# A change to a kernel

A Trainium2 kernel in raw Bass. Each change is traced through the code before it is run; then its result is given, and at the end why.

## The inputs

From the reference program:

~~~python
D_MODEL = 1024
BATCH = 1
SEQ = 1024
DEPTH = 2
DEC_BATCH = 8
DEC_SEQ = 8
PAST_LEN = 8192
PAGE_SIZE = 128
N_EVEN = (DEPTH + 1) // 2
N_ODD = DEPTH // 2
HEAD_DIM = 64
SB_HEADS = 8
SB_WIDTH = SB_HEADS * HEAD_DIM
SB_BLOCK = 128
SSM_WIDTH = D_MODEL // 2
SSM_GROUP = 16
SSM_GROUPS = SSM_WIDTH // SSM_GROUP
SSM_STATE = 64
DIL_PATTERNS = ((128, 1), (512, 4), (2048, 16))
DIL_HEADS = 4
DIL_WIDTH = DIL_HEADS * HEAD_DIM
DIL_BLOCK = 128
ML_HEADS = 4
ML_HEAD_DIM = 128
ML_WIDTH = ML_HEADS * ML_HEAD_DIM
ML_CHUNK = 64
D_FF = 4 * D_MODEL
ROPE_THETA = 10000.0
LN_EPS = 1e-5
DN_ALPHA = (2 * DEPTH) ** 0.25
DN_BETA = (8 * DEPTH) ** -0.25
EVEN_IN = 3 * SB_WIDTH + SSM_WIDTH
EVEN_OUT = SB_WIDTH + SSM_WIDTH
ODD_IN = 3 * len(DIL_PATTERNS) * DIL_WIDTH + 4 * ML_WIDTH + 2 * ML_HEADS
ODD_OUT = DIL_WIDTH + ML_WIDTH
kernel_name = "hybrid_sb_s5_dilated_mlstm_step"
~~~

The reference program's inputs, by name, type and shape:

~~~text
x_prompt: float32 [1, 1024, 1024]
x_sample: float32 [8, 8, 1024]
cache_sb_kv: float32 [1, 640, 128, 2, 8, 64]
state_ssm: float32 [1, 8, 2, 32, 64]
cache_dil0_kv: float32 [1, 8, 128, 2, 4, 64]
cache_dil1_kv: float32 [1, 8, 512, 2, 4, 64]
cache_dil2_kv: float32 [1, 8, 2048, 2, 4, 64]
state_mlstm_c: float32 [1, 8, 4, 128, 128]
state_mlstm_n: float32 [1, 8, 4, 128]
state_mlstm_m: float32 [1, 8, 4]
page_table: int32 [8, 64]
w_in_even: float32 [1, 1024, 2048]
w_out_even: float32 [1, 1024, 1024]
sb_bias: float32 [1, 8]
ssm_lambda_re: float32 [1, 32, 64]
ssm_lambda_im: float32 [1, 32, 64]
ssm_log_dt: float32 [1, 32]
ssm_b_re: float32 [1, 32, 64, 16]
ssm_b_im: float32 [1, 32, 64, 16]
ssm_c_re: float32 [1, 32, 16, 64]
ssm_c_im: float32 [1, 32, 16, 64]
ssm_d: float32 [1, 32, 16]
ssm_w_glu: float32 [1, 512, 512]
w_in_odd: float32 [1, 1024, 4360]
w_out_odd: float32 [1, 768, 1024]
mlstm_b_if: float32 [1, 2, 4]
ln_mix_g: float32 [2, 1024]
ln_mix_b: float32 [2, 1024]
ln_ffn_g: float32 [2, 1024]
ln_ffn_b: float32 [2, 1024]
ffn_w1: float32 [2, 1024, 4096]
ffn_w2: float32 [2, 4096, 1024]
~~~

## The kernel

This version passes the check below. Parts that the changes do not touch are left out, as marked.

~~~python
from contextlib import ExitStack
import numpy as np
import concourse.bass as bass
import concourse.mybir as mybir
F32 = mybir.dt.float32
I32 = mybir.dt.int32
F32R = mybir.dt.float32r
ALU = mybir.AluOpType
ACT = mybir.ActivationFunctionType
AX = mybir.AxisListType
P = 128
SEQ = 1024
# ... lines 13 to 93 left out
def turn_and_project(K, T, xH, xL, qT_at, uT_at):
    nc, io = K.nc, K.io
    w_in = io["w_in_even"][0].rearrange("(k p) n -> p k n", p=P)
    RING, PIECES, NB = 4, 4, 6
    PK = KD // PIECES
    with ExitStack() as ctx:
# ... lines 100 to 146 left out
        def low_tile(v, t):
            r = rows_of(t)
            for h in range(2):
                f, cols = slice(4 * h, 4 * h + 4), slice(t * P, t * P + r)
                v.wait_ge(x_high, 2 * t + h + 1)
                v.tensor_tensor(xL[:, f, cols], turn_b[h][:, :, 0:r], xH[:, f, cols].bitcast(F32), ALU.subtract).then_inc(x_low, 1)
# ... lines 153 to 278 left out
def stick_prompt(K, T, I, space):
# ... lines 280 to 284 left out
    with ExitStack() as ctx:
# ... lines 286 to 301 left out
        with nc.Block() as block:
# ... lines 303 to 404 left out
            def _(a):
                def shares(k):
# ... lines 407 to 409 left out
                    for hh in range(2):
# ... lines 411 to 413 left out
                        ins = a.activation(l[:, u % LS, n0:n1], zp[k % 2][hh][:, 0:n1 - n0], ACT.Sigmoid, bias=less[:, h:h + 1], scale=-HD ** -0.5)
                        if n1 == ke:
                            ins.then_inc(left, 1)
                    for hh in range(2):
# ... lines 418 to 420 left out
                        a.activation(z[u % ZS][:, n0:n1], zp[k % 2][hh][:, 0:n1 - n0], ACT.Sigmoid, bias=bias[:, h:h + 1], scale=HD ** -0.5).then_inc(read, 1)
# ... lines 422 to 492 left out
def stick_sample(K, T, I, factors):
    nc, io = K.nc, K.io
    with ExitStack() as ctx:
# ... lines 496 to 511 left out
        S = {n: K.sem("ss_" + n) for n in (
            "set", "qbd", "zn", "dve", "wn", "wnt", "wntc", "pvn", "newacc", "k_turned", "logits",
            "share", "kept", "summed", "weights", "w_turned", "wT_ready", "pv_done", "om", "sel", "out", "znc", "nkept", "nsh")}
# ... lines 515 to 517 left out
        with nc.Block() as block:
# ... lines 519 to 696 left out
            def _(a):
# ... lines 698 to 703 left out
                def shares(g):
# ... lines 705 to 707 left out
                    a.activation(l[:, g % 3, 0:2 * PAGE], zb[g % 2][:, 0:2 * PAGE], ACT.Sigmoid, bias=less[:, :], scale=-HD ** -0.5).then_inc(S["kept"], 1)
                    if g >= 2:
                        a.wait_ge(S["weights"], g - 1)
                    a.activation(z[:, g % 2, :], zb[g % 2][:, 0:2 * PAGE], ACT.Sigmoid, bias=bias[:, :], scale=HD ** -0.5).then_inc(S["share"], 1)
# ... lines 712 to 720 left out
                a.activation(flat(ln_[:, :, :]), flat(zn[:, :, :]), ACT.Sigmoid, bias=less[:, :], scale=-HD ** -0.5).then_inc(S["nkept"], 1)
                a.wait_ge(S["nkept"], 1)
                a.activation(flat(zn[:, :, :]), flat(zn[:, :, :]), ACT.Sigmoid, bias=bias[:, :], scale=HD ** -0.5).then_inc(S["nsh"], 1)
# ... lines 724 to 735 left out
SG, SC, SS = 32, 16, 64
SJ = SG * SS // P
# ... lines 738 to 744 left out
LC = DS
# ... lines 746 to 769 left out
class SpaceFactors:
    def __init__(self, K, I, ctx):
        self.K, self.I = K, I
# ... lines 773 to 782 left out
    def scalar(self, a):
# ... lines 784 to 789 left out
        a.activation(m8, lrdt, ACT.Exp, scale=float(LC)).then_inc(self.mag_set, 1)
# ... lines 791 to 795 left out
    def vector(self, v):
# ... lines 797 to 860 left out
        while m < LC:
            er, ei = pw[:, 0, 1:m + 1, :], pw[:, 1, 1:m + 1, :]
            lr_, li_ = (pw[:, r, m:m + 1, :].to_broadcast([P, m, SJ]) for r in range(2))
            parts = [small[:, n * 4 * SJ:n * 4 * SJ + m * SJ].rearrange("p (t j) -> p t j", j=SJ) for n in range(4)]
            for part, x, y in zip(parts, (er, ei, er, ei), (lr_, li_, li_, lr_)):
# ... lines 866 to 874 left out
        while m < NCH:
            nj = min(SJ, QUARTER * NCH // m)
            for j in range(0, SJ, nj):
                js = slice(j, j + nj)
                er, ei = E[:, 0, js, 0:m], E[:, 1, js, 0:m]
                lr_, li_ = (E[:, r, js, m - 1:m].to_broadcast([P, nj, m]) for r in range(2))
                ta, tb_ = (q[:, 0:nj * m].rearrange("p (j m) -> p j m", j=nj) for q in (ea, eb))
                beside(v.tensor_tensor(ta, er, lr_, ALU.mult))
# ... lines 883 to 885 left out
                beside(v.tensor_tensor(ta, er, li_, ALU.mult))
# ... lines 887 to 890 left out
def state_space(K, T, I, F):
# ... lines 892 to 894 left out
    with ExitStack() as ctx:
# ... lines 896 to 910 left out
        W = LC * SJ * SC
# ... lines 912 to 919 left out
        S = {n: K.sem("s5_" + n) for n in ("h0ld", "cld", "padz", "kz", "caz", "own", "wr", "wi",
                                           "cturn", "cS", "hturn", "h0", "wturn", "bT", "kd", "KT", "xd", "xc", "cat", "ca",
                                           "rin", "pin", "scan", "pback", "Hset", "Hn", "yd", "yc", "lastr", "fin", "fturn", "osem", "sto")}
        pw, bb, m8, E = F.pw, F.bb, F.m8, F.E
        halves = [(SS * a, slice(SC * a, SC * a + SC)) for a in range(2)]
        with nc.Block() as block:
# ... lines 926 to 950 left out
            def _(a):
                def clear(dst, sem):
                    zero = K.ident[:, 0:1].to_broadcast([P, dst.shape[1]])
                    a.activation(dst, zero, ACT.Copy, scale=0.0).then_inc(sem, 1)
# ... lines 955 to 957 left out
                for r in range(2):
                    a.wait_ge(S["cturn"], r + 1)
                    for lo, cols in halves:
                        src = tb[r][lo:lo + SS, :].rearrange("p (j c) -> p j c", c=2 * SC)[:, :, cols]
                        for dst in (cS[lo:lo + SS, r], cpad[lo:lo + SS, r, :, cols]):
                            a.activation(dst, src, ACT.Copy, scale=1.0 if r == 0 else -1.0).then_inc(S["cS"], 1)
# ... lines 964 to 966 left out
                a.activation(h0[:, 1], src[:, 1], ACT.Copy, scale=-1.0).then_inc(S["h0"], 1)
# ... lines 968 to 985 left out
            def _(v):
# ... lines 987 to 996 left out
                for r, (x, y, op, sem) in enumerate(((0, 1, ALU.subtract, S["wr"]), (1, 0, ALU.add, S["wi"]))):
                    beside(v.tensor_tensor(wide(wa), ap(0), ba(x), ALU.mult))
                    tt(wide(wb_), ap(1), ba(y), ALU.mult)
                    for lo, cols in halves:
                        step(v.tensor_tensor(pad[lo:lo + SS, r, :, :, cols], wide(wa)[lo:lo + SS], wide(wb_)[lo:lo + SS], op))
                    v.sem_inc(sem, 1)
                def output_weights():
# ... lines 1004 to 1008 left out
                    for r, op in enumerate((ALU.add, ALU.subtract)):
                        beside(v.tensor_tensor(wide(ca), cc(0), ap1(r), ALU.mult))
                        tt(wide(cb), cc(1), ap1(1 - r), ALU.mult)
                        for lo, cols in halves:
                            beside(v.tensor_tensor(CA[lo:lo + SS, r, :, :, cols], wide(ca)[lo:lo + SS], wide(cb)[lo:lo + SS], op))
# ... lines 1014 to 1017 left out
                def forward(q):
                    js = slice(QUARTER * q, QUARTER * (q + 1))
                    er, ei = E[:, 0, js, :], E[:, 1, js, :]
# ... lines 1021 to 1025 left out
                    beside(v.tensor_tensor(quarter(pa), xr, er, ALU.mult))
# ... lines 1027 to 1029 left out
                    beside(v.tensor_tensor(quarter(gi_), xi, er, ALU.mult))
# ... lines 1031 to 1040 left out
                def back(q):
                    js = slice(QUARTER * q, QUARTER * (q + 1))
                    er, ei = E[:, 0, js, :], E[:, 1, js, :]
                    gr_, gi_ = (quarter(G[q % 2][:, r, :]) for r in range(2))
                    beside(v.tensor_tensor(quarter(pa), gr_, er, ALU.mult))
# ... lines 1046 to 1050 left out
                    tt(quarter(pb), gi_, er, ALU.mult)
# ... lines 1052 to 1179 left out
def gate_and_project(K, T, ahead):
# ... lines 1181 to 1183 left out
    with ExitStack() as ctx:
# ... lines 1185 to 1192 left out
        with nc.Block() as block:
# ... lines 1194 to 1221 left out
            def _(a):
                for s in range(NG):
                    a.wait_ge(cubic, s + 1)
                    c = sq[:, :, tokens(s)]
                    a.activation(c, c, ACT.Sigmoid, scale=float(GELU_A * GELU_B)).then_inc(sig, 1)
# ... lines 1227 to 1243 left out
def project_and_norm(K, tag, weights, kt, residual, gain, bias, high_part, low, ahead, given=None, high_w=None):
    nc, io = K.nc, K.io
    LAG = 2
    with ExitStack() as ctx:
# ... lines 1248 to 1260 left out
        with nc.Block() as block:
# ... lines 1262 to 1329 left out
            def _(v):
                step = Chain(v, steps)
                def add(t):
# ... lines 1333 to 1339 left out
                    for c in range(2):
                        cols = slice(c * 512, (c + 1) * 512)
                        v.wait_ge(done, 2 * t + c + 1)
                        v.scalar_tensor_tensor(K.x[0:r, t, cols], K.x[0:r, t, cols], ALPHA, out_b[(2 * t + c) % 4][0:r, :],
                                               ALU.mult, ALU.add).then_inc(added, 1)
                        v.wait_ge(added, 2 * t + c + 1)
                        v.bn_stats(stats[0:r, t, c, :], K.x[0:r, t, cols]).then_inc(steps, 1)
# ... lines 1347 to 1361 left out
                def split_low(t):
                    r = rows_of(t)
                    for h in range(2):
                        v.wait_ge(high, 2 * t + h + 1)
                        f, cols = slice(4 * h, 4 * h + 4), slice(t * P, t * P + r)
                        v.tensor_tensor(low[:, f, cols], turn_b[(2 * t + h) % 4][:, :, 0:r], high_part[:, f, cols].bitcast(F32),
# ... lines 1368 to 1437 left out
def unit_of_up(pe, bank, u, w_high, w_low, xH, xL):
    (n0, nn), fs = THIRDS[u // KF], slice(u % KF * P, (u % KF + 1) * P)
    for k in range(KD):
        x_high, x_low = xH[:, k, n0:n0 + nn], xL[:, k, n0:n0 + nn]
        for n, (w, x) in enumerate(((w_high, x_high), (w_high, x_low), (w_low, x_high))):
            mm = pe.matmul(bank[:, 0:nn], w[:, k, fs], x, start=(k == 0 and n == 0), stop=(k == KD - 1 and n == 2))
    return mm
def feed_forward(K, tag, layer, xH, xL, first_w1, gain, bias, rows, ahead=None):
# ... lines 1446 to 1448 left out
    UP, DOWN = KF * 3, 2 * TT
    flat = lambda ap: ap.rearrange("p a b -> p (a b)")
    HSLOTS = 3
    with ExitStack() as ctx:
# ... lines 1453 to 1468 left out
        dn_b = [ctx.enter_context(nc.psum_tensor(f"{tag}_d{i}", [P, 512], F32)) for i in range(4)]
# ... lines 1470 to 1496 left out
        with nc.Block() as block:
# ... lines 1498 to 1535 left out
            def _(pe):
# ... lines 1537 to 1550 left out
                def go_down(i, c):
# ... lines 1552 to 1554 left out
                    for u in range(DOWN):
                        ts, cs = slice(u // 2 * P, (u // 2 + 1) * P), slice(u % 2 * 512, (u % 2 + 1) * 512)
                        pe.wait_ge(added, count(i, c, DOWN, u + 1))
                        bank = dn_b[(c * DOWN + u) % 4]
                        if u < DOWN - 2:
                            mm = products(bank[:, :], [((hh[:, s, k, ts], hl[:, s, k, ts]), (w2h[:, k, cs], w2l[:, k, cs])) for k in range(KF)])
                        else:
                            for n, (k, w) in enumerate((k, w) for k in range(KF) for w in (w2h, w2l)):
                                mm = pe.matmul(bank[:, :], hh[:, s, k, ts], w[:, k, cs], start=(n == 0), stop=(n == 2 * KF - 1))
                        mm.then_inc(down, 1)
                def part_of_sum(u, s):
                    high_w, low_w = ((w2h, w2l), (last_w2h, last_w2l))[s]
                    ts, cs = slice(u // 2 * P, (u // 2 + 1) * P), slice(u % 2 * 512, (u % 2 + 1) * 512)
                    bank = dn_b[u % 4]
                    if u >= DOWN - 2 and s == 0:
                        pe.matmul(bank[0:NSMP, :], K.ident[NSMP:P, NSMP:P], K.x[NSMP:P, TT - 1, cs], start=True, stop=False)
                    for k in range(KF):
                        if u < DOWN - 2:
                            out, high, low = bank[:, :], hh[:, s, k, ts], hl[:, s, k, ts]
                        else:
                            out, high, low = bank[0:NSMP, :], hh[:, s, k, SEQ:NT], hh[:, s, k, NT:NTP]
# ... lines 1576 to 1614 left out
            def _(a):
# ... lines 1616 to 1651 left out
                def keep_turned(t):
                    r = rows_of(t)
                    for q in range(2 if t < LATE else 1):
                        n = 2 * t + q
                        a.wait_ge(turned, n + 1)
                        for f in range(4):
                            k = 4 * q + f
                            ins = a.activation(turned_to(t, k), up_b[n % 4][:, f * P:f * P + r], ACT.Identity,
                                               bias=gcol[:, 1, k:k + 1], scale=gcol[:, 0, k:k + 1])
# ... lines 1661 to 1663 left out
                for t in range(TT + LAG):
                    if t < TT:
# ... lines 1666 to 1669 left out
                        a.activation(K.x[0:r, t, :], K.x[0:r, t, :], ACT.Identity, bias=shift[0:r, t:t + 1],
                                     scale=rstd[0:r, t:t + 1]).then_inc(normed, 1)
# ... lines 1672 to 1776 left out
DILH = 4
# ... lines 1778 to 1941 left out
def dilated_both(K, G, g, weights, ahead):
# ... lines 1943 to 1949 left out
    before = [tile_tokens(g - 1, t).start >= tile_step(g - 1) for t in range(NTL)]
    with ExitStack() as ctx:
# ... lines 1952 to 1959 left out
        z, pT = sb("z", [P, 2, DILH, 2 * P]), sb("pT", [P, 2, DILH, 2 * P])
# ... lines 1961 to 1968 left out
        mask_ld, logits, z_ready, m_ready, exps, probs, lse_ready, w_turned, pT_ready, out_done, o_copied, l_turned, l_copied, dv, lg = (
            K.sem(tag + n) for n in ("mld", "lgt", "z", "m", "e", "p", "lse", "t", "pT", "o", "oc", "lt", "lc", "dv", "lg"))
# ... lines 1971 to 1988 left out
        with nc.Block() as block:
# ... lines 1990 to 2006 left out
            def _(pe):
# ... lines 2008 to 2059 left out
                def values(u):
# ... lines 2061 to 2063 left out
                    for h in range(DILH):
                        lo = HD * (h % 2)
                        for kb in kbs:
                            mm = pe.matmul(o_b[lo:lo + HD, h // 2, :], pvd[:, u - 1 + kb, h * HD:(h + 1) * HD],
                                           pT[:, u % 2, slot(h), kb * P:(kb + 1) * P], start=(kb == kbs[0]), stop=(kb == 1))
# ... lines 2069 to 2086 left out
            def _(v):
# ... lines 2088 to 2110 left out
                def scale(u):
# ... lines 2112 to 2132 left out
                for t in range(TT):
# ... lines 2134 to 2138 left out
                    if t < NTL:
                        scale(t)
# ... lines 2141 to 2158 left out
            def _(a):
# ... lines 2160 to 2177 left out
                def keep_weights(u, half):
# ... lines 2179 to 2182 left out
                    a.activation(pT[:, u % 2, 2 * half:2 * half + 2, lo:], pt_b[:, :, lo:], ACT.Copy).then_inc(pT_ready, 1)
# ... lines 2184 to 2216 left out
def keys_of_third(pe, bank, w, at, xT, n):
    n0, nn = THIRDS[n]
    for k in range(KD):
        mm = pe.matmul(bank[:, 0:nn], w[:, k, at:at + P], xT[:, k, n0:n0 + nn], start=(k == 0), stop=(k == KD - 1))
    return mm
DECAYED = 3 + 1 + 3 + 1 + 2 + 3
def last_prompt_and_rows(K, G, weights, next_weights, first_keys):
# ... lines 2224 to 2226 left out
    NTL, ZN = SEQ // P, 3
# ... lines 2228 to 2230 left out
    Mrow, cols, wold = G["Mrow"], G["cols"], G["wold"]
    with ExitStack() as ctx:
        sb = lambda name, shape: ctx.enter_context(nc.sbuf_tensor(tag + name, shape, F32))
        ps = lambda name, shape: ctx.enter_context(nc.psum_tensor(f"{tag}ps_{name}", shape, F32))
        z, pT = sb("z", [P, ZN, DILH, 2 * P]), sb("pT", [P, 2, DILH, 2 * P])
# ... lines 2236 to 2240 left out
        mask_ld, logits, z_ready, m_ready, exps, probs, lse_ready, w_turned, pT_ready, out_done, o_copied, l_turned, l_copied, own, lg = (
            K.sem(tag + n) for n in ("mld", "lgt", "z", "m", "e", "p", "lse", "t", "pT", "o", "oc", "lt", "lc", "dv", "lg"))
# ... lines 2243 to 2249 left out
        gs, before, end_m, ends, one, m_out, wo = (row(n, [MH, NSMP]) for n in ("gs", "bf", "em", "ends", "one", "mo", "wo"))
# ... lines 2251 to 2258 left out
        with nc.Block() as block:
# ... lines 2260 to 2279 left out
            def _(pe):
# ... lines 2281 to 2302 left out
                def values(u):
# ... lines 2304 to 2306 left out
                    for h in range(DILH):
                        lo = HD * (h % 2)
                        for kb in kbs:
                            mm = pe.matmul(o_b[lo:lo + HD, h // 2, :], vd[:, u - 1 + kb, h * HD:(h + 1) * HD],
                                           pT[:, u % 2, slot(h), kb * P:(kb + 1) * P], start=(kb == kbs[0]), stop=(kb == 1))
# ... lines 2312 to 2352 left out
            def _(v):
# ... lines 2354 to 2366 left out
                def scale(u):
# ... lines 2368 to 2415 left out
                def keep_columns():
                    v.wait_ge(pe_s, 4)
                    for b in range(3):
                        nt = min(4, TT - 4 * b)
                        for t in range(nt):
                            r = rows_of(4 * b + t)
                            step(v.tensor_copy(cols[0:r, 4 * b + t, :, :],
                                               banks[b][0:r, t * P:(t + 1) * P].rearrange("p (q r) -> p q r", r=32)[:, :, 0:MH]))
                    step(v.tensor_copy(wold[:, :, :], banks[3][:, 0:MH * NE].rearrange("p (h n) -> p h n", h=MH)))
# ... lines 2425 to 2430 left out
                for t in range(NTL + 1):
                    if t < NTL:
                        centre(t)
                    if t >= 1:
                        scale(t - 1)
# ... lines 2436 to 2439 left out
            def _(a):
                load_exp_and_ln(nc)
                def keep_weights(u, half):
# ... lines 2443 to 2446 left out
                    a.activation(pT[:, u % 2, 2 * half:2 * half + 2, lo:], pt_b[:, :, lo:], ACT.Copy).then_inc(pT_ready, 1)
# ... lines 2448 to 2452 left out
                def row_exponents():
# ... lines 2454 to 2456 left out
                    a.activation(R[64:64 + MH, :], l[:, :], ACT.Exp, scale=-1.0).then_inc(ac, 1)
# ... lines 2458 to 2601 left out
MH, MD = 4, 128
# ... lines 2603 to 2607 left out
def mlstm_project(K, G, first_slab):
    nc, io = K.nc, K.io
    w_in = io["w_in_odd"][0].rearrange("(k p) n -> p k n", p=P)
    mqT, mkT, kn, ve, og = G["mqT"], G["mkT"], G["kn"], G["ve"], G["og"]
# ... lines 2612 to 2639 left out
    with ExitStack() as ctx:
# ... lines 2641 to 2644 left out
        s_bank = [ctx.enter_context(nc.psum_tensor(f"mp_s{i}", [P, 512], F32)) for i in range(4)]
# ... lines 2646 to 2658 left out
        pT = [[pT0[:, 0:4], pT0[:, 4:8]], [pT1[0][:, :, :, :], pT1[1][:, :, :, :]], [pT2[:, 0:4], pT2[:, 4:8]]]
# ... lines 2660 to 2666 left out
        n_b = [s_bank[1 + i][0:NSMP, 0:2 * NSMP].rearrange("p (a k) -> p a k", a=2) for i in range(2)]
# ... lines 2668 to 2671 left out
        q_out, mask_ld, mult, red, pv = (K.sem("mp_" + n) for n in ("qo", "mk", "mu", "red", "pv"))
# ... lines 2673 to 2677 left out
        with nc.Block() as block:
            @block.sync
            def _(sp):
                def keys(n):
                    g, b = divmod(n, DB)
# ... lines 2683 to 2705 left out
            def _(p):
                p.memset(ve[:, :, :, MD:MD + 1], 1.0).then_inc(ones, 1)
                p.wait_ge(ones, 1)
                for half in range(2):
                    p.memset(pT[1][half].rearrange("p b c r -> p (b c r)"), 0.0).then_inc(zeroed, 1)
                p.wait_ge(zeroed, 2)
                for n in range(NKV):
                    g, b = divmod(n, DB)
# ... lines 2714 to 2722 left out
            def _(pe):
# ... lines 2724 to 2747 left out
                def scores(g):
# ... lines 2749 to 2753 left out
                    for h in range(DILH):
                        lo = HD * (h % 2)
                        pe.matmul(n_b[h % 2][:, h // 2, :], qk[lo:lo + HD, h // 2, :], qk[lo:lo + HD, 2 + h // 2, :], start=True, stop=True)
# ... lines 2757 to 2778 left out
                def values(g, pair):
# ... lines 2780 to 2782 left out
                    for c in range(C):
                        for n in (first, first + 1):
                            b = n % DB
                            lo = QUAD * (b % 4)
                            mm = pe.matmul(o_b[lo:lo + QUAD, b // 4, :], pT[g][b // 4][:, b % 4, c, :], vc[:, n % 2, c * DW:(c + 1) * DW],
# ... lines 2788 to 2801 left out
                for i in range(len(units)):
# ... lines 2803 to 2812 left out
                    if i in value_units:
                        values(*divmod(value_units.index(i), DB // 2))
            @block.scalar
            def _(a):
                load_exp_and_ln(nc)
                def copy(i):
# ... lines 2819 to 2822 left out
                    if kind in ("k", "q"):
                        dst = mkT if kind == "k" else mqT
                        a.activation(dst[:, f, n[0]:n[0] + n[1]], b[:, 0:n[1]], ACT.Copy).then_inc(copied, 1)
                    elif kind == "v":
                        a.activation(ve[0:r, f, 2 * half:2 * half + 2, 0:MD], b[0:r, 0:MSLAB].rearrange("p (h d) -> p h d", h=2),
                                     ACT.Copy).then_inc(copied, 1)
                    elif kind == "kn":
                        a.activation(kn[0:r, f, :], b[0:r, :], ACT.Copy, scale=MD ** -0.5).then_inc(copied, 1)
# ... lines 2831 to 2842 left out
                def keep_probabilities(g):
# ... lines 2844 to 2848 left out
                    for h in range(DILH):
                        for half in range(2):
                            src = pT_b[:, slot(h), QUAD * half:QUAD * (half + 1)].rearrange("p (b i) -> p b i", b=4)
                            if C == 1:
                                a.activation(pT[g][half][:, :, 0, DS * h:DS * (h + 1)], src, ACT.Copy)
                            else:
                                dst = pT[g][half].rearrange("p b c r -> p b (c r)")
# ... lines 2856 to 2867 left out
                def load_values(pair):
                    for n in (2 * pair, 2 * pair + 1):
                        g, b = divmod(n, DB)
# ... lines 2871 to 2893 left out
            def _(v):
# ... lines 2895 to 2898 left out
                def reduce(n):
                    g, b = divmod(n, DB)
# ... lines 2901 to 2903 left out
                def centre(g):
# ... lines 2905 to 2907 left out
                    for half in range(2):
                        step(v.scalar_tensor_tensor(z[:, 2 * half:2 * half + 2, P:NK], n_b[half], HD ** -0.5,
# ... lines 2910 to 2913 left out
                    v.tensor_tensor(z[:, :, :], z[:, :, :], wide(m[:, :], NK), ALU.subtract).then_inc(centred, 1)
                def scale(g):
                    v.wait_ge(exps, g + 1)
                    step(v.reciprocal(rl[:, :], l[:, :]))
                    v.tensor_tensor(z[:, :, :], z[:, :, :], wide(rl[:, :], NK), ALU.mult).then_inc(scaled, 1)
                def log_sum(g):
                    v.wait_ge(logs, g + 1)
                    if g >= 1:
                        v.wait_ge(l_turned, g)
                    v.tensor_tensor(lse[:, :], l[:, :], m[:, :], ALU.add).then_inc(lse_set, 1)
                    v.wait_ge(lse_set, g + 1)
                def mask_heads(g):
                    v.wait_ge(pv, DB // 2 * (g + 1))
                    if g == 0:
                        v.wait_ge(rows_ld, 16 * 8)
                    else:
                        v.wait_ge(gathered, g)
                    v.tensor_tensor(om[:, :, :], o_b, hm[:, :].unsqueeze(1).to_broadcast([P, 2, DW]), ALU.mult).then_inc(masked, 1)
                def finish(g):
                    v.wait_ge(gathered, g + 1)
                    v.wait_ge(new_kept, g + 1)
                    v.tensor_tensor(G["oTs"][g][:, :, :], on[:, :, :], oT_b, ALU.add).then_inc(fin, 1)
                for w in range(4):
                    for b in range(DB):
                        n = DB * w + b
                        if w >= 2 and b == 0:
                            mask_heads(w - 2)
                        if w >= 1 and b == 1:
                            centre(w - 1)
                        if w >= 2 and b == 2:
                            finish(w - 2)
                        if w >= 1 and b == 3:
                            scale(w - 1)
                        if w >= 1 and b == 4:
                            log_sum(w - 1)
                        if n < NKV:
                            reduce(n)
                mask_heads(2)
                finish(2)
def mlstm_states(K, G, ahead):
    nc, io = K.nc, K.io
    mqT, mkT, kn, ve, og, Mrow, cols, wold = (G[n] for n in ("mqT", "mkT", "kn", "ve", "og", "Mrow", "cols", "wold"))
    units = [(c, h) for c in range(NCK) for h in range(MH)]
    NU = len(units)
    W, L, RING = MD + 1, TT - 1, 4
    STEPS = NU + 5
# ... lines 2960 to 2966 stand in the diff
        CT, mask, Mall = sb("CT", [P, MH, W]), sb("mask", [P, P]), sb("Mall", [P, RING, MH, P])
        e, pT, kw, hg = (sb(n, [P, 2, P]) for n in ("e", "pT", "kw", "hg"))
        nm, den = sb("nm", [P, 2, W]), sb("den", [P, 2, 2])
        kept_at = G["rows_at"] + 4 * 2 * DB * P
        cs, ns, sns = (nc.alloc_sbuf_tensor_at(name, shape, F32, offset=kept_at + 4 * at) for name, shape, at in (
            ("mc_cs", [P, MH, P], 0), ("mc_ns", [MH, P], MH * P), ("ms_ns", [DB * MH, P], (MH + 1) * P)))
        rows = lambda name, shape: ctx.enter_context(nc.sbuf_tensor("ms_" + name, shape, F32))
        sCT = rows("CT", [P, 2, DB, W])
        craw = nc.alloc_sbuf_tensor_at("ms_craw", [P, 2, DB, P], F32, offset=K.xT_at + 4 * 6 * NT)
        scs = nc.alloc_sbuf_tensor_at("ms_cs", [P, 2, DB, P], F32, offset=G["rows_at"])
        nraw, nT, nTo = rows("nraw", [DB * MH, P]), rows("nT", [P, DB, MH]), rows("nTo", [P, DB, MH])
        selh, smask, bmask = rows("selh", [MH, MH, P]), rows("mask", [NSMP, NSMP]), rows("bmask", [NSMP, DB])
# ... lines 2979 to 2985 stand in the diff
        sv_b = sn_b[0:NSMP, 2 * NSMP:2 * NSMP + 2 * W].rearrange("p (a k) -> p a k", a=2)
        sh_b = sn_b[:, 2 * NSMP + 2 * W:3 * NSMP + 2 * W]
        nTo_b = sn_b[0:DB * MH, 2 * NSMP:2 * NSMP + P]
        ld, sc, ex, er, pr, nd, hr, ht, hc, kwr, ud, cu, dv, fin, c_done, c0 = (
            K.sem("mc_" + n) for n in ("ld", "sc", "ex", "er", "pr", "nd", "hr", "ht", "hc", "kw", "ud", "cu", "dv", "fin", "cd", "c0"))
        sto = K.late_sem("mc_sto", 48)
        n_scaled, masked, dil_kept, m_ld = K.sem("mc_nsc"), K.sem("mc_masked"), K.sem("mc_dk"), [K.sem(f"mc_m{c}") for c in range(RING)]
        s_ld, tin, cin, s_sc, ms_, s_ex, s_pr, s_nd, ur, s_hr, s_ht, s_hc, pre, to, co, s_sto, nin, kr, pd = (
            K.sem("ms_" + n) for n in ("ld", "tin", "cin", "sc", "ms", "ex", "pr", "nd", "ur", "hr", "ht", "hc", "pre",
                                       "to", "co", "sto", "nin", "kr", "pd"))
        qz, wsr, nTr, nk, nTd = (K.sem("ms_" + n) for n in ("qz", "wsr", "nTr", "nk", "nTd"))
        cl, st = [K.sem("ms_cl0"), K.sem("ms_cl1")], [K.late_sem(f"ms_st{i}", 32) for i in range(2)]
        with nc.Block() as block:
            @block.sync
            def _(sp):
                def running(c):
                    if c >= RING:
                        sp.wait_ge(ex, MH * (c - RING + 1))
                    sp.dma_start(Mall[:, c % RING], G["Mrow_kept"][:, c * P:(c + 1) * P].partition_broadcast(P)).then_inc(m_ld[c % RING], 16)
                def state(h):
                    if h >= 2:
                        sp.wait_ge(tin, 2 * (h - 1))
                    sp.dma_start(craw[:, h % 2], io["state_mlstm_c"][0, :, h].rearrange("b v k -> v b k")).then_inc(cl[h % 2], 16)
# ... lines 3009 to 3016 stand in the diff
                sp.dma_start(bmask[:, :], io["c_bmask"]).then_inc(s_ld, 16)
                running(1)
                state(0)
                running(2)
                running(3)
                state(1)
                sp.wait_ge(dil_kept, 1)
                ahead.start(sp)
                running(4)
                running(5)
                state(2)
                keep(0)
                running(6)
                running(7)
                state(3)
                for h in range(1, MH):
                    keep(h)
                sp.wait_ge(fin, 2)
                sp.dma_start(io["mlstm_c_prompt"][0, 0].rearrange("h v k -> v h k"), cs[:, :, :]).then_inc(sto, 16)
                sp.dma_start(io["mlstm_n_prompt"][0, 0], ns[:, :]).then_inc(sto, 16)
                sp.wait_ge(s_sto, 1)
                sp.dma_start(io["mlstm_n_sample"][0].rearrange("b h k -> (b h) k"), sns[:, :]).then_inc(sto, 16)
            @block.tensor
            def _(pe):
                def scores(u):
                    c, h = units[u]
                    t = slice(c * P, (c + 1) * P)
                    if u >= 1:
                        pe.wait_ge(pr, u)
                    pe.matmul(s_b[:, 0, :], mkT[:, h, t], mqT[:, h, t], start=True, stop=True).then_inc(sc, 1)
# ... lines 3047 to 3065 stand in the diff
                        pe.wait_ge(hc, u)
                    pe.transpose(h_b[:, :], hg[:, u % 2, :], K.ident[:, :]).then_inc(ht, 1)
                def sample_scores(h):
                    if h == 0:
                        pe.wait_ge(s_ld, 64)
                        pe.transpose(sh_b[:, 0:DB * MH], nraw[:, :], K.ident[0:DB * MH, 0:DB * MH]).then_inc(nin, 1)
                        pe.wait_ge(nTr, 1)
                    else:
                        pe.wait_ge(s_hc, h)
                    pe.matmul(ss_b[:, 0, :], mkT[:, h, SEQ:NT], mqT[:, h, SEQ:NT], start=True, stop=True)
                    pe.matmul(ss_b[:, 1, :], selh[:, h, 0:NSMP], Mrow[:, SEQ:NT], start=True, stop=True).then_inc(s_sc, 1)
                def state_in(h, q):
                    if q == 1:
                        pe.wait_ge(cin, 3 * h + 1)
                    else:
                        pe.wait_ge(cl[h % 2], 16 * (h // 2 + 1))
                        if h >= 1:
                            pe.wait_ge(co, 2 * h)
                    for b in range(4):
                        mm = pe.transpose(t_b[:, b, :], craw[:, h % 2, 4 * q + b, :], K.ident[:, :])
                    mm.then_inc(tin, 1)
                def sample_values(h):
                    pe.wait_ge(cin, 3 * h + 3)
                    pe.wait_ge(pre, h + 1)
                    pe.wait_ge(s_pr, h + 1)
                    for b in range(DB):
                        pe.matmul(sv_b[:, 1, :], qm[:, b, :], sCT[:, h % 2, b, :], start=(b == 0), stop=(b == DB - 1))
                    pe.matmul(sv_b[:, 0, :], spT[:, :], ve[0:NSMP, L, h, :], start=True, stop=True).then_inc(s_nd, 1)
                def new_states(h, i):
                    b0, b1 = GROUPS[i]
                    if i == 0:
                        pe.wait_ge(kr, h + 1)
                        if h >= 1:
                            pe.wait_ge(ur, 3 * h)
                    if i == 2:
                        pe.wait_ge(ur, 3 * h + 1)
                    for b in range(b0, b1):
                        mm = pe.matmul(su_b[i % 2][:, b - b0, :], kwm[:, b, :], ve[0:NSMP, L, h, :], start=True, stop=True)
                    mm.then_inc(pd, 1)
                def sample_turn(h):
                    pe.wait_ge(s_hr, h + 1)
                    pe.transpose(sh_b[:, 0:NSMP], shg[:, :], K.ident[0:NSMP, 0:NSMP]).then_inc(s_ht, 1)
                def state_out(h, q):
                    if q == 1:
                        pe.wait_ge(co, 2 * h + 1)
                    else:
# ... lines 3112 to 3138 left out
                pe.wait_ge(cu, NU)
                for h in range(MH):
                    mm = pe.transpose(s_b[:, h, :], CT[:, h, 0:MD], K.ident[:, :])
                mm.then_inc(c_done, 1)
                pe.wait_ge(hc, NU)
                pe.transpose(h_b[0:MH, :], CT[:, :, MD:W].rearrange("p a b -> p (a b)"), K.ident[:, :]).then_inc(c_done, 1)
# ... lines 3145 to 3148 left out
            def _(p):
                def add_mask(c):
                    p.wait_ge(m_ld[c % RING], 16 * (c // RING + 1))
                    p.tensor_tensor(Mall[:, c % RING], Mall[:, c % RING], mask[:, :].unsqueeze(1).to_broadcast([P, MH, P]), ALU.add).then_inc(masked, 1)
                def place_queries(h):
                    if h >= 1:
                        p.wait_ge(s_nd, h)
                    for b in range(DB):
                        ins = p.tensor_copy(qm[:, b, b * DS:(b + 1) * DS], mqT[:, h, SEQ + b * DS:SEQ + (b + 1) * DS])
                    ins.then_inc(pre, 1)
                def place_keys(h):
                    if h >= 1:
                        p.wait_ge(pd, 3 * h)
                    p.tensor_tensor(wsm[:, :], bmask[:, :], cols[0:NSMP, L, 3, h:h + 1].to_broadcast([NSMP, DB]), ALU.mult).then_inc(wsr, 1)
                    p.wait_ge(wsr, h + 1)
                    p.tensor_tensor(kwm[:, :, :], kn[0:NSMP, L, h * MD:(h + 1) * MD].unsqueeze(1).to_broadcast([NSMP, DB, P]),
                                    wsm[:, :].unsqueeze(2).to_broadcast([NSMP, DB, P]), ALU.mult).then_inc(kr, 1)
                p.memset(qm[:, :, :].rearrange("p a b -> p (a b)"), 0.0).then_inc(qz, 1)
                p.wait_ge(ld, 16)
                add_mask(0)
                p.tensor_copy(K.xT[:, 0:2, :], G["cT"][:, :, :]).then_inc(dil_kept, 1)
                add_mask(1)
                p.wait_ge(qz, 1)
                p.wait_ge(s_ld, 64)
                for u in range(2, NU):
                    c, h = units[u]
                    if h == 1 and 2 <= c + 1 < NCK:
                        add_mask(c + 1)
                    if sample_at(u, 2) is not None:
                        place_queries(sample_at(u, 2))
                    if sample_at(u, 4) is not None:
                        place_keys(sample_at(u, 4))
                p.wait_ge(dil_kept, 1)
                p.wait_ge(masked, NCK)
            @block.vector
            def _(v):
                step = Chain(v, dv)
                v.memset(CT[:, :, :].rearrange("p a b -> p (a b)"), 0.0).then_inc(c0, 1)
                def weights(u):
                    v.wait_ge(ex, u + 1)
                    v.wait_ge(sc, u + 1)
                    if u >= 2:
                        v.wait_ge(nd, u - 1)
                    v.scalar_tensor_tensor(pT[:, u % 2, :], s_b[:, 0, :], MD ** -0.5, e[:, u % 2, :], ALU.mult, ALU.mult).then_inc(pr, 1)
                def outputs(u):
                    c, h = units[u]
# ... lines 3195 to 3205 stand in the diff
                    step(v.reciprocal(f, d))
                    if u >= 2:
                        v.wait_ge(ht, u - 1)
                    v.scalar_tensor_tensor(hg[:, u % 2, :], n[:, 0:MD], f, og[:, c, h * MD:(h + 1) * MD], ALU.mult, ALU.mult).then_inc(hr, 1)
                def sample_exponents(h):
                    if h == 0:
                        v.wait_ge(s_ld, 64)
                    v.wait_ge(s_sc, h + 1)
                    v.tensor_tensor(se[:, :], ss_b[:, 1, :], smask[:, :], ALU.add).then_inc(ms_, 1)
                def sample_weights(h):
                    v.wait_ge(s_ex, h + 1)
                    if h >= 1:
                        v.wait_ge(s_nd, h)
                    v.scalar_tensor_tensor(spT[:, :], ss_b[:, 0, :], MD ** -0.5, se[:, :], ALU.mult, ALU.mult).then_inc(s_pr, 1)
                def sample_outputs(h):
                    v.wait_ge(s_nd, h + 1)
                    step(v.tensor_scalar(snm[:, :], sv_b[:, 1, :], cols[0:NSMP, L, 1, h:h + 1], None, ALU.mult))
                    step(v.tensor_tensor(snm[:, :], snm[:, :], sv_b[:, 0, :], ALU.add))
                    d, f = sden[:, 0:1], sden[:, 1:2]
                    step(v.scalar_tensor_tensor(d, snm[:, MD:W], -1.0, snm[:, MD:W], ALU.mult, ALU.max))
                    step(v.tensor_tensor(d, d, cols[0:NSMP, L, 2, h:h + 1], ALU.max))
                    step(v.reciprocal(f, d))
                    if h >= 1:
                        v.wait_ge(s_ht, h)
                    v.scalar_tensor_tensor(shg[:, :], snm[:, 0:MD], f, og[0:NSMP, L, h * MD:(h + 1) * MD], ALU.mult, ALU.mult).then_inc(s_hr, 1)
                def decay(h):
                    c = sCT[:, h % 2, :, :]
                    step(v.tensor_tensor(c, c, wold[:, h, NCK:NE].unsqueeze(2).to_broadcast([P, DB, W]), ALU.mult))
                def add_states(h, i):
                    b0, b1 = GROUPS[i]
                    v.wait_ge(pd, 3 * h + i + 1)
                    v.tensor_tensor(sCT[:, h % 2, b0:b1, :], sCT[:, h % 2, b0:b1, :], su_b[i % 2][:, 0:b1 - b0, :], ALU.add).then_inc(ur, 1)
                def keep_sums(h):
                    v.wait_ge(ur, 3 * h + 3)
                    v.tensor_copy(nTo[:, :, h:h + 1], sCT[:, h % 2, :, MD:W]).then_inc(nk, 1)
                for s in range(STEPS):
                    if 2 <= s < NU + 2:
                        outputs(s - 2)
                    if s < NU:
                        weights(s)
                    if sample_at(s, 8) is not None:
                        add_states(sample_at(s, 8), 1)
                        add_states(sample_at(s, 8), 2)
                        keep_sums(sample_at(s, 8))
                    if sample_at(s, 1) is not None:
                        sample_exponents(sample_at(s, 1))
                    if sample_at(s, 3) is not None:
                        sample_weights(sample_at(s, 3))
                    if sample_at(s, 6) is not None:
                        sample_outputs(sample_at(s, 6))
                    if sample_at(s, 7) is not None:
                        decay(sample_at(s, 7))
                        add_states(sample_at(s, 7), 0)
                v.wait_ge(nk, MH)
                v.sem_inc(nTd, 1)
                v.wait_ge(c_done, 2)
                v.tensor_copy(cs[:, :, :], s_b[:, :, :]).then_inc(fin, 1)
                v.tensor_copy(ns[:, :], h_b[0:MH, :]).then_inc(fin, 1)
            @block.scalar
            def _(a):
                def state_in(h, q):
                    if h >= 2 and q == 0:
                        a.wait_ge(to, 2 * (h - 1))
                        a.wait_ge(nk, h - 1)
                    a.wait_ge(tin, 2 * h + q + 1)
                    a.activation(sCT[:, h % 2, 4 * q:4 * q + 4, 0:MD], t_b[:, :, :], ACT.Copy).then_inc(cin, 1)
                    if q == 1:
                        a.activation(sCT[:, h % 2, :, MD:W], nT[:, :, h:h + 1], ACT.Copy).then_inc(cin, 1)
                def sample_exponents(h):
                    a.wait_ge(ms_, h + 1)
                    a.activation(se[:, :], se[:, :], ACT.Exp, bias=cols[0:NSMP, L, 0, h:h + 1], scale=-1.0).then_inc(s_ex, 1)
                def keep_sample(h):
                    a.wait_ge(s_ht, h + 1)
                    a.activation(K.xT[:, 2 + h, SEQ:NT], sh_b[:, 0:NSMP], ACT.Copy).then_inc(s_hc, 1)
                def state_out(h, q):
                    if h >= 2 and q == 0:
                        a.wait_ge(st[h % 2], 16 * (h // 2))
                    a.wait_ge(to, 2 * h + q + 1)
                    a.activation(scs[:, h % 2, 4 * q:4 * q + 4, :], t_b[:, :, :], ACT.Copy).then_inc(co, 1)
                for s in range(STEPS):
                    if s < NU:
                        c, h = units[s]
                        a.wait_ge(masked, c + 1)
                        if s >= 2:
                            a.wait_ge(pr, s - 1)
                        a.activation(e[:, s % 2, :], Mall[:, c % RING, h, :], ACT.Exp, bias=cols[:, c, 0, h:h + 1], scale=-1.0).then_inc(ex, 1)
# ... lines 3292 to 3298 stand in the diff
                    if sample_at(s, 8) is not None:
                        keep_sample(sample_at(s, 8))
                    if sample_at(s, 2) is not None:
                        sample_exponents(sample_at(s, 2))
                    for q in range(2):
                        if sample_at(s, 10 + q) is not None:
                            state_out(sample_at(s, 10 + q), q)
                        if sample_at(s, 4 + q) is not None:
                            state_in(sample_at(s, 4 + q), q)
                    if 1 <= s <= NU:
                        u = s - 1
                        c, h = units[u]
# ... lines 3311 to 3317 stand in the diff
                        a.wait_ge(ht, u + 1)
                        a.activation(K.xT[:, 2 + h, c * P:(c + 1) * P], h_b[:, :], ACT.Copy).then_inc(hc, 1)
                a.wait_ge(nin, 2)
                a.activation(sns[:, :], nTo_b, ACT.Copy).then_inc(s_sto, 1)
def program(nc, io):
    with ExitStack() as ctx:
        K = Kernel(nc, io, ctx)
        with ExitStack() as even:
            uT = even.enter_context(nc.sbuf_tensor("uT", [P, 4, NT], F32, side="right"))
            uT_at = nc._sbuf_addr_for_side("right")
            space = SpaceInputs(K, even)
            sample = even.enter_context(ExitStack())
            inputs = SampleInputs(K, sample)
            with ExitStack() as attn:
                T = {"uT": uT}
                T["qTs"] = sample.enter_context(nc.sbuf_tensor("qTs", [P, 4, NSMP], F32, side="right"))
                T["kTs"] = sample.enter_context(nc.sbuf_tensor("kTs", [P, 4, NSMP], F32, side="right"))
                T["vs"] = sample.enter_context(nc.sbuf_tensor("vs", [NSMP, 512], F32, side="right"))
                T["qT"] = attn.enter_context(nc.sbuf_tensor("qT", [P, 4, NT], F32, side="right"))
                qT_at = nc._sbuf_addr_for_side("right")
                T["kT"] = attn.enter_context(nc.sbuf_tensor("kT", [P, 4, NT], F32, side="right"))
                T["v"] = attn.enter_context(nc.sbuf_tensor("v_sb", [P, TT, 512], F32, side="right"))
                with ExitStack() as split:
                    parts = [split.enter_context(nc.sbuf_tensor(n, [P, KD, NTP], F32R)) for n in ("xHe", "xLe")]
                    turn_and_project(K, T, *parts, qT_at, uT_at)
                K.new_x("x", ctx)
                layer = ctx.enter_context(ExitStack())
                K.new_xT("xT0", layer)
                stick_prompt(K, T, inputs, space)
            with ExitStack() as made:
                factors = SpaceFactors(K, space, made)
                stick_sample(K, T, inputs, factors)
                sample.close()
                K.next_stage()
                state_space(K, T, space, factors)
            weights = Ahead(K, "po0_w", [P, 8, D], io["w_out_even"][0].rearrange("(k p) n -> p k n", p=P))
            po0_at = nc._sbuf_addr_for_side("right")
            gate_and_project(K, T, weights)
            ffn = ctx.enter_context(ExitStack())
            high, low = K.high_xT("xH0"), ffn.enter_context(nc.sbuf_tensor("xL0", [P, KD, NT], F32R))
            w1 = first_w1(K, 0)
            with nc.sbuf_tensor("po0_wh1", [P, 4, D], F32R) as second:
                high_w = HighWeights(po0_at, nc.alloc_sbuf_tensor_at("po0_wh0", [P, 4, D], F32R, offset=uT_at), second)
                project_and_norm(K, "po0", weights, 8, K.x_given, io["ln_mix_g"][0], io["ln_mix_b"][0], high[:, :, :], low[:, :, :], w1, high_w=high_w)
            weights.close()
        x_spill = [nc.dram_tensor(f"x_spill{t}", (rows_of(t), D), F32, kind="Internal").ap() for t in range(TT)]
# ... lines 3364 to 3376 left out
        G["Mrow"], G["cols"], G["wold"] = (kept.enter_context(nc.sbuf_tensor(n, shape, F32)) for n, shape in (
            ("Mrow", [MH, NT]), ("cols", [P, TT, 4, MH]), ("wold", [P, MH, NE])))
        G["Mrow_kept"] = nc.dram_tensor("Mrow_kept", (MH, SEQ), F32, kind="Internal").ap()
        with ExitStack() as dil:
# ... lines 3381 to 3409 left out
            G["mqT"] = nc.alloc_sbuf_tensor_at("mqT", [P, MH, NT], F32, offset=K.x_at)
# ... lines 3411 to 3417 left out
        with ExitStack() as ml:
            sb = lambda name, shape: ml.enter_context(nc.sbuf_tensor(name, shape, F32))
            G["ve"] = sb("ve", [P, TT, MH, MD + 1])
# ... lines 3421 to 3549 left out
~~~

## The check

Each version is built for the chip and then run in the instruction-level simulator with its race detector on. The run must end, and the outputs must be finite and agree with the reference within bounds. A version can fail by a data race, a semaphore race, a deadlock, NaN or inf, wrong values, a read of memory that it has not written, or a refusal by the build. The simulator fills memory that was never written with NaN and refuses most reads of bytes that still belong to an earlier tile.

## Change 1, to the kernel above

~~~diff
--- before.py
+++ after.py
@@ -2960,7 +2960,7 @@
     PER = NU // MH
     GROUPS = [(0, 3), (3, 6), (6, 8)]
     def sample_at(s, j):
-        h, off = divmod(s - j, PER)
+        h, off = divmod(s - 1 - j, PER)
         return h if off == 0 and 0 <= h < MH else None
     with ExitStack() as ctx:
         sb = lambda name, shape: ctx.enter_context(nc.sbuf_tensor("mc_" + name, shape, F32))
@@ -2979,7 +2979,8 @@
         qm, kwm, wsm = rows("qm", [P, DB, NSMP]), rows("kwm", [NSMP, DB, P]), rows("wsm", [NSMP, DB])
         se, spT, shg, snm, sden = rows("e", [NSMP, NSMP]), rows("pT", [NSMP, NSMP]), rows("hg", [NSMP, P]), rows("nm", [NSMP, W]), rows("den", [NSMP, 2])
         bank = lambda name, shape: ctx.enter_context(nc.psum_tensor(name, shape, F32))
-        s_b, n_b, u_b, h_b = bank("mc_s", [P, MH, P]), bank("mc_n", [P, 2, W]), bank("mc_u", [P, W]), bank("mc_h", [P, P])
+        s_b, h_b = bank("mc_s", [P, MH, P]), bank("mc_h", [P, P])
+        nu_b = [bank(f"mc_nu{i}", [P, 3, W]) for i in range(2)]
         t_b, sn_b = bank("ms_t", [P, 4, P]), bank("ms_sn", [P, 512])
         su_b = [bank(f"ms_u{i}", [P, 3, W]) for i in range(2)]
         ss_b = sn_b[0:NSMP, 0:2 * NSMP].rearrange("p (a k) -> p a k", a=2)
@@ -3009,8 +3010,8 @@
                 def keep(h):
                     sp.wait_ge(co, 2 * (h + 1))
                     sp.dma_start(io["mlstm_c_sample"][0, :, h].rearrange("b v k -> v b k"), scs[:, h % 2]).then_inc(st[h % 2], 16)
+                running(0)
                 sp.dma_start(mask[:, :], io["c_mlmask"]).then_inc(ld, 16)
-                running(0)
                 sp.dma_start(nraw[:, :], io["state_mlstm_n"][0].rearrange("b h k -> (b h) k")).then_inc(s_ld, 16)
                 sp.dma_start(selh[:, :, :], io["c_selh"]).then_inc(s_ld, 16)
                 sp.dma_start(smask[:, :], io["c_mlmask_s"]).then_inc(s_ld, 16)
@@ -3047,19 +3048,19 @@
                 def values(u):
                     c, h = units[u]
                     t = slice(c * P, (c + 1) * P)
-                    if u >= 1:
-                        pe.wait_ge(er, u)
-                    else:
+                    if u >= 2:
+                        pe.wait_ge(er, u - 1)
+                    if u == 0:
                         pe.wait_ge(c0, 1)
                     if u >= MH:
                         pe.wait_ge(cu, u - MH + 1)
-                    pe.matmul(n_b[:, 1, :], mqT[:, h, t], CT[:, h, :], start=True, stop=True)
+                    pe.matmul(nu_b[u % 2][:, 1, :], mqT[:, h, t], CT[:, h, :], start=True, stop=True)
                     pe.wait_ge(pr, u + 1)
-                    pe.matmul(n_b[:, 0, :], pT[:, u % 2, :], ve[:, c, h, :], start=True, stop=True).then_inc(nd, 1)
+                    pe.matmul(nu_b[u % 2][:, 0, :], pT[:, u % 2, :], ve[:, c, h, :], start=True, stop=True).then_inc(nd, 1)
                     pe.wait_ge(kwr, u + 1)
-                    if u >= 1:
-                        pe.wait_ge(cu, u)
-                    pe.matmul(u_b[:, :], kw[:, u % 2, :], ve[:, c, h, :], start=True, stop=True).then_inc(ud, 1)
+                    if u >= 2:
+                        pe.wait_ge(cu, u - 1)
+                    pe.matmul(nu_b[u % 2][:, 2, :], kw[:, u % 2, :], ve[:, c, h, :], start=True, stop=True).then_inc(ud, 1)
                 def turn(u):
                     pe.wait_ge(hr, u + 1)
                     if u >= 1:
@@ -3195,11 +3196,11 @@
                     n = nm[:, u % 2, :]
                     v.wait_ge(nd, u + 1)
                     v.wait_ge(n_scaled, u + 1)
-                    v.tensor_tensor(n, n, n_b[:, 0, :], ALU.add).then_inc(er, 1)
+                    v.tensor_tensor(n, n, nu_b[u % 2][:, 0, :], ALU.add).then_inc(er, 1)
                     v.wait_ge(er, u + 1)
                     v.wait_ge(ud, u + 1)
                     v.wait_ge(c0, 1)
-                    v.scalar_tensor_tensor(CT[:, h, :], CT[:, h, :], wold[:, h, c:c + 1], u_b[:, :], ALU.mult, ALU.add).then_inc(cu, 1)
+                    v.scalar_tensor_tensor(CT[:, h, :], CT[:, h, :], wold[:, h, c:c + 1], nu_b[u % 2][:, 2, :], ALU.mult, ALU.add).then_inc(cu, 1)
                     d, f = den[:, u % 2, 0:1], den[:, u % 2, 1:2]
                     step(v.scalar_tensor_tensor(d, n[:, MD:W], -1.0, n[:, MD:W], ALU.mult, ALU.max))
                     step(v.tensor_tensor(d, d, cols[:, c, 2, h:h + 1], ALU.max))
@@ -3292,7 +3293,7 @@
                         if s >= 2:
                             a.wait_ge(ud, s - 1)
                         a.activation(kw[:, s % 2, :], kn[:, c, h * MD:(h + 1) * MD], ACT.Copy, scale=cols[:, c, 3, h:h + 1]).then_inc(kwr, 1)
-                    if s == 0:
+                    if s == 1:
                         a.wait_ge(nin, 1)
                         a.activation(nT[:, :, :].rearrange("p b h -> p (b h)"), sh_b[:, 0:DB * MH], ACT.Copy).then_inc(nTr, 1)
                         a.wait_ge(nTr, 1)
@@ -3311,7 +3312,7 @@
                         a.wait_ge(nd, u + 1)
                         if u >= 2:
                             a.wait_ge(hr, u - 1)
-                        a.activation(nm[:, u % 2, :], n_b[:, 1, :], ACT.Copy, scale=cols[:, c, 1, h:h + 1]).then_inc(n_scaled, 1)
+                        a.activation(nm[:, u % 2, :], nu_b[u % 2][:, 1, :], ACT.Copy, scale=cols[:, c, 1, h:h + 1]).then_inc(n_scaled, 1)
                     if 3 <= s < NU + 3:
                         u = s - 3
                         c, h = units[u]
~~~

### Trace

1. Hunks in order.
- `sample_at` uses `s - 1 - j`: every sample event moves one step later.
- Banks: `n_b` [P,2,W] and `u_b` [P,W] become `nu_b[0..1]`, [P,3,W] each. Slot 0 holds intra-chunk values, slot 1 the state product, slot 2 the state update.
- Sync queue: `running(0)` goes ahead of the mask load (`m_ld[0]`, `ld`).
- PE `values`: the `er` wait becomes `u - 1` for u >= 2, the `cu` wait becomes `u - 1` for u >= 2, and all three matmuls write `nu_b[u % 2]`.
- Vector `outputs`: slot 0 is read by the add, slot 2 by the `CT` update.
- Scalar: the `nT` copy runs at s == 1 instead of 0, and `nm` reads slot 1 of `nu_b[u % 2]`.

2. Shift, facts. SEQ 1024 in chunks of 128 gives 8 chunks; with 4 heads NU = 32, PER = 8, STEPS = 37. An event with offset j for head h now falls at s = 1 + j + 8h. The latest printed offset is 11 (`state_out` with q = 1): head 3 gives 1 + 11 + 24 = 36, the last trip of `range(37)`. On the Pool, `range(2, NU)` sees `place_queries` at 3, 11, 19, 27 and `place_keys` at 5, 13, 21, 29, all below 32. No printed event is dropped. The PE main loop is left out, so its limit cannot be read.

3. Could the move of the `nT` copy block? The scalar engine at s == 1 has already issued e(0), kw(0), e(1), kw(1). e(1) needs `masked` 1 and no `pr` value; kw(1) needs no `ud`, because that wait starts at s >= 2. It then waits `nin` 1, which comes from the transpose in `sample_scores(0)`. That transpose waits only `s_ld` 64, and `pe.wait_ge(nTr, 1)` is met by the copy. If the PE calls `sample_scores(0)` after `scores(1)`, the latter waits `pr` 1, which needs `ex` 1 and `sc` 1, both available. No printed wait turns this into a cycle.

4. DMA order. `running(0)` increments `m_ld[0]`, the mask `ld`. The Pool waits `ld` 16 before `add_mask(0)`, and `add_mask(0)` waits `m_ld[0]` 16. Separate semaphores, each at its full count, so the swap changes nothing but timing.

5. Space. One `nu_b` takes 3 * 129 * 4 = 1548 bytes per partition, inside one 2 KiB bank. Tensors before: s, n, u, h, t, sn and two su, eight in all; after: s, h, two nu, t, sn, two su, again eight. `su_b` already has this shape. Matmul outputs are 129 fp32 columns inside one bank and the operands are unchanged. Legal.

6. Reuse of the bytes. `values(2)` writes slot 1 and slot 0 of `nu_b[0]` after `er` 1. `er` 1 is raised by the add of unit 0, which read slot 0 and waited `n_scaled` 1, so the scalar read of slot 1 is done too. Slot 2 is written by unit 2 after `cu` 1, the increment of the reader for unit 0. Middle trip u = 17: `er` 16 and `cu` 16 cover unit 15. Last trip u = 31: `er` 30 and `cu` 30 cover unit 29. Byte by byte, every slot is protected. `kw(s)` waits `ud` s - 1, which covers kw(s - 2), and the `CT` read at u >= 4 still waits `cu` u - 3.

7. Accumulation bits. The slot 2 matmul has `start=True` and clears the bits of the whole bank. Slots 0 and 1 are each a finished single matmul with start and stop, and clearing bits leaves data alone. No value is lost by that.

8. Does the shared bank meet two engines at once? For unit u the PE issues slot 1, then slot 0 `.then_inc(nd, 1)`, then `pe.wait_ge(kwr, u + 1)`, a `cu` wait, and the slot 2 matmul. The scalar engine waits `nd` u + 1 and reads slot 1 of that same bank. Take u = 0. `kwr` 1 comes from kw(0) at scalar step s = 0; `nm` for unit 0 comes at s = 1, after it. So `kwr` 1 may already hold when the slot 0 matmul completes. From then on the PE may write slot 2 of `nu_b[0]` while the scalar engine reads slot 1, all 128 partitions on both sides.

9. Is there any wait that separates the two? For the write to follow the read, the PE would need `n_scaled` 1 or `er` 1 before slot 2; `values(0)` has neither, and for u = 0 there is no `cu` wait. For the read to follow the write, the scalar engine would need `ud` 1 before `nm(0)`. At s = 1 it waits no `ud`. In the middle, u = 10: `nm(10)` runs at s = 11 after kw(11), which waited `ud` 10, the update of unit 9; the update of unit 10 raises `ud` to 11. The slot 2 matmul waits `kwr` 11 and `cu` 9, both earlier than the read. At u = 31, s = 32, no kw is issued, and `nd` 32 alone gates the read. Nothing orders the pair on any trip.

10. The vector add has the same exposure: `v.wait_ge(nd, u + 1)` and `n_scaled` precede its read of slot 0, while `v.wait_ge(ud, u + 1)` comes only after the add. The Trainium skill's PSUM page says a TensorE write together with a ScalarE or VectorE access to one bank and quadrant is a collision even at disjoint columns: an error is raised and reads return wrong data. Before the change the update went to `u_b`, a different bank, so this overlap was harmless. The finding stands.

11. A further pair: the slot 1 write of `values(u + 2)` waits `er` u + 1, but the vector read of slot 2 for unit u ends with `cu` u + 1, after `er`. The explicit `cu` wait before slot 1 is only `u - 1` for that unit. Whether an earlier `scores` wait on `pr` closes this depends on the order in the left-out PE loop; it stays open and is not needed.

12. Weighing. Shift, deadlock, space and byte reuse closed on the printed lines. The PE write of slot 2 against the scalar read of slot 1, and against the vector add on slot 0, lie in one bank with no ordering from unit 0 onward, so this is met first. The forecast is a race reported as a PSUM bank conflict; the remaining doubt is whether the detector judges PSUM by bank or only by bytes, since the bytes are disjoint.

Verdict before the run: it fails with a data race (chance of passing: 17 in 100).

### Result

The version failed with a data race.

~~~text
PsumBankConflict: PSUM bank conflict (core 0): Activation READ(mc_nu1) and the earlier PE WRITE(mc_nu1) both use PSUM bank 3, partitions 0-31, and nothing orders them: the earlier instruction is PE instruction #15418 and engine Activation is only synchronized with PE instructions through #15417.
Prior Instruction I-32460 :  PE Matmult wait:S[mc_kw]>=2 out=[dt.float32@mc_nu1_set+258:[[387, 128], [1, 129]]] in=[dt.float32@ve_set+129:[[4644, 128], [1, 129]], dt.float32@mc_kw_set+128:[[256, 128], [1, 128]]] start_tensor_calc=True stop_tensor_calc=True tile_size=(128, 128) tile_position=(0, 0)  update:S[mc_ud]++1
Current Instruction I-33870 : ACT Activation wait:S[mc_nd]>=2 out=[dt.float32@mc_nm_set+129:[[258, 128], [1, 129]]] in=[dt.float32@mc_nu1_set+129:[[387, 128], [1, 129]], 0, dt.float32@cols_set+5:[[144, 128], [1, 1]], 0] func=ActivationFunctionType.Copy  update:S[mc_nsc]++1
~~~

## Trying a fix

Steps 8 to 10 found it: in bank 3 PE #15418 is unit 1's slot 2 write (`mc_kw` 2, offset 258); the Activation's slot 1 read (offset 129, `mc_nd` 2) knows only #15417. Both reads need `ud`. Step 11's open pair needs `cu` before slot 1.

~~~diff
--- before.py
+++ after.py
@@ -3050,5 +3050,5 @@
                     t = slice(c * P, (c + 1) * P)
                     if u >= 2:
-                        pe.wait_ge(er, u - 1)
+                        pe.wait_ge(cu, u - 1)
                     if u == 0:
                         pe.wait_ge(c0, 1)
@@ -3197,7 +3197,7 @@
                     v.wait_ge(nd, u + 1)
                     v.wait_ge(n_scaled, u + 1)
+                    v.wait_ge(ud, u + 1)
                     v.tensor_tensor(n, n, nu_b[u % 2][:, 0, :], ALU.add).then_inc(er, 1)
                     v.wait_ge(er, u + 1)
-                    v.wait_ge(ud, u + 1)
                     v.wait_ge(c0, 1)
                     v.scalar_tensor_tensor(CT[:, h, :], CT[:, h, :], wold[:, h, c:c + 1], nu_b[u % 2][:, 2, :], ALU.mult, ALU.add).then_inc(cu, 1)
@@ -3310,5 +3310,5 @@
                         u = s - 1
                         c, h = units[u]
-                        a.wait_ge(nd, u + 1)
+                        a.wait_ge(ud, u + 1)
                         if u >= 2:
                             a.wait_ge(hr, u - 1)
~~~

Waiting `ud` u + 1 puts both reads after all three matmuls of the unit; `cu` u - 1 before slot 1 puts the next use of the bank after the last read, since `cu` follows `er` and `n_scaled`. Slot 2 needs only kw(u) and `outputs(u - 2)`, both issued before `nm(u)`, so no printed cycle appears. No space changes. The left-out PE loop under the shifted sample steps is the remaining risk. Chance of passing: 86 in 100.

The patched version passed the check.

The run confirms that the patched version is race-free under the simulator's detector; it was not run on a chip. The patch cures the fault and keeps both `nu_b` banks. It gives up overlap of the two reads with the slot 2 matmul; the three hunks were not tested apart. The move of the vector's `ud` wait adds no order beside the scalar hunk: the add waits `n_scaled` u + 1, which the scalar copy now raises only after `ud` u + 1. The forecast's "Slot 2 needs only kw(u) and `outputs(u - 2)`" omits `pe.wait_ge(pr, u + 1)`, ahead of it in the PE queue.

## Why change 1 failed

The deciding rule stands in the message and in the Trainium skill's PSUM page: two engines may not touch one bank and 32-partition quadrant unordered. Before the change, `u_b` in a bank of its own protected these lines.

A chip is exposed too: that page measures such an overlap as `PSUM_COLLISION` with wrong data read, even at disjoint columns. Not run on a chip.

The trace in hindsight. Steps 8 and 9 decided it, with the reported pair of slots. Step 9's "Nothing orders the pair on any trip" is too wide, and step 8's example of u = 0 doubtful: before `nm` of unit 0 the scalar queue passes `a.wait_ge(nin, 1)`, which likely orders it after `values(0)`; the PE loop is left out. The report names unit 1, so step 12's "from unit 0 onward" is unproved. Step 9's "`nd` 32 alone gates the read" omits `hr` 30, which still does not cover slot 2. Its middle trip, u = 10, omits `ms_` 2 and `to` 1, which the scalar queue passes at s = 11 before that copy; both follow PE work, and the left-out loop decides whether they cover slot 2 there. The result settles step 12's doubt: the detector judges by bank. Step 11 rested on left-out order and the message does not settle it; the patched version closes it, as `values(u + 2)` waits `cu` u + 1 before slot 1. Step 10's vector pair is likewise gone there, as the add now follows the `ud` wait.

To carry over. When matmul outputs that had separate PSUM banks are packed into one, check that every other engine's read or write of any slot is ordered, before or after, against each matmul into the same bank and 32-partition quadrant, not only against the matmul of its own slot.
